# A change to a kernel

A Trainium2 kernel in raw Bass. Each change is traced through the code before it is run; then its result is given, and at the end why.

## The inputs

From the reference program:

~~~python
D_MODEL = 1024
BATCH = 1
SEQ = 512
DEPTH = 1
MEM_LEN = 256
SSM_WIDTH = 512
SSM_GROUP = 16
SSM_GROUPS = SSM_WIDTH // SSM_GROUP
SSM_STATE = 64
SSM_DT_MIN = 1e-3
SSM_DT_MAX = 1e-1
SSM_EIG_CLIP = -1e-4
N_HEADS = 16
N_KV_HEADS = 4
HEAD_DIM = 64
GQA_GROUP = N_HEADS // N_KV_HEADS
CMP_BLOCK = 32
CMP_STRIDE = 16
CMP_HIDDEN = 256
SLC_BLOCK = 64
SLC_TOP_N = 8
WINDOW = 512
Q_BLOCK = 64
SEL_BIG = 1e9
X_HEADS = 4
X_HEAD_DIM = D_MODEL // X_HEADS
D_FF = 256 * ((8 * D_MODEL + 3 * 256 - 1) // (3 * 256))
DEEPNORM_ALPHA = (2.0 * DEPTH) ** 0.25
DEEPNORM_BETA = (8.0 * DEPTH) ** -0.25
LN_EPS = 1e-5
Q_WIDTH = N_HEADS * HEAD_DIM
KV_WIDTH = 2 * N_KV_HEADS * HEAD_DIM
IN_SPLITS = (SSM_WIDTH, Q_WIDTH, KV_WIDTH, KV_WIDTH, KV_WIDTH, 3 * N_HEADS, 2 * D_MODEL)
IN_WIDTH = sum(IN_SPLITS)
kernel_name = "hybrid_s5_nsa_deepnorm_layer"
~~~

The reference program's inputs, by name, type and shape:

~~~text
x: float32 [1, 512, 1024]
mem: float32 [1, 256, 1024]
ln_emb_g: float32 [1024]
ln_emb_b: float32 [1024]
w_in: float32 [1, 1024, 5168]
ssm_a_re: float32 [1, 32, 64]
ssm_a_im: float32 [1, 32, 64]
ssm_b_re: float32 [1, 32, 64, 16]
ssm_b_im: float32 [1, 32, 64, 16]
ssm_c_re: float32 [1, 32, 16, 64]
ssm_c_im: float32 [1, 32, 16, 64]
ssm_d: float32 [1, 512]
ssm_log_dt: float32 [1, 32]
ssm_w_glu: float32 [1, 512, 512]
ssm_b_glu: float32 [1, 512]
ssm_w_out: float32 [1, 512, 1024]
cmp_pos: float32 [1, 2, 32, 64]
cmp_w1: float32 [1, 2, 2048, 256]
cmp_b1: float32 [1, 2, 256]
cmp_w2: float32 [1, 2, 256, 64]
nsa_w_out: float32 [1, 1024, 1024]
w_out: float32 [1, 1024, 1024]
ln1_g: float32 [1, 1024]
ln1_b: float32 [1, 1024]
xattn_w_q: float32 [1, 1024, 1024]
xattn_w_kv: float32 [1, 1024, 2048]
xattn_w_o: float32 [1, 1024, 1024]
ln2_g: float32 [1, 1024]
ln2_b: float32 [1, 1024]
ffn_w_in: float32 [1, 1024, 5632]
ffn_w_out: float32 [1, 2816, 1024]
ln3_g: float32 [1, 1024]
ln3_b: float32 [1, 1024]
~~~

## The kernel

This version passes the check below. Parts that the changes do not touch are left out, as marked.

~~~python
import math
from contextlib import ExitStack
import concourse.bass as bass
from concourse import mybir
ALU = mybir.AluOpType
ACT = mybir.ActivationFunctionType
AX = mybir.AxisListType
F32 = mybir.dt.float32
F32R = mybir.dt.float32r
P = 128
D = 1024
T = 512
KT = D // P
MEM = 256
NG, GC, NS = 32, 16, 64
NGP = NG // 2
CH = 8
NCH = T // CH
NH, NKV, HD = 16, 4, 64
NCMP = 31
DFF = 2816
KF = DFF // P
XH = 4
ALPHA = 2.0 ** 0.25
EPS = 1e-5
MASKED = -1e30
MAX_FLOOR = -1e25
SLOPES = [2.0 ** (-8.0 * (h + 1) / NH) for h in range(NH)]
TWO_PI = 2 * math.pi
PI_A = 6.28125
PI_B = 0.0019340515136719
PI_C = TWO_PI - PI_A - PI_B
ROUND = 1.5 * 2.0 ** 23
C_U, C_Q, C_KVC, C_KVS, C_KVW, C_GN, C_GM = 0, 512, 1536, 2048, 2560, 3072, 3120
STAGES = [("u", 4), ("kvc", 4), ("q", 8), ("k", 4), ("gmixa", 4), ("glu", 2), ("gmixb", 4), ("sso", 4), ("v", 4),
          ("gmixc", 8), ("nsa", 8), ("wx", 16),
          ("xv", 8), ("xq", 8), ("xo", 8), ("fin", 2 * KF), ("fout", KF)]
BLOCKS = {}
UNITS = 4 * NH * 2
SCORE_BANKS = (0, 1, 6)
XSCORE_BANKS, XTURN = (2, 3, 0, 1), 3
DELTA_BANK = (0, 5)
TURN, PV = 8, 10
RING = 10
O_STEP = 11
CMP_SCORE, CMP_EXP, CMP_SUM, CMP_TURN, CMP_COPY = 16, 19, 21, 25, 26
def unit(u):
    return 4 * (u // 16 % 2) + u % 16 // 4, u // 2 % 2, u % 2, 3 - u // 32
_at = 0
for _n, _c in STAGES:
    BLOCKS[_n] = _at
    _at += _c
NBLOCKS = _at
def build(nc, I, out):
    KB = 1024
    BASE = 16512
    RG = 72 * KB
    RX = 104 * KB
    RC = 202 * KB
    def at(name, shape, off, dt=F32):
        return nc.alloc_sbuf_tensor_at(name, shape, dt, offset=BASE + int(off))
    wraw = [at(f"wraw{r}", [P, 1024], r * 4 * KB) for r in range(4)]
    wlo = [at(f"wlo{r}", [P, 1024], r * 4 * KB, F32R) for r in range(4)]
    whi = [at(f"whi{s}", [P, 1024], (16 + s * 4) * KB, F32R) for s in range(2)]
    whi_ffn = whi + [at(f"whi_ffn{s}", [P, 1024], RX + (82 + 4 * s) * KB, F32R) for s in range(2)]
    hF = at("hF", [P, KT, T], 24 * KB)
    hHi = at("hHi", [P, KT, T], 40 * KB, F32R)
    hLo = at("hLo", [P, KT, T], 56 * KB, F32R)
    G = at("G", [P, 2 * KT, T], RX)
    ident = at("ident", [P, P], RC)
    mean_w = at("mean_w", [P, P], RC + 512)
    alpha_w = at("alpha_w", [P, P], RC + 512)
    vecT = at("vecT", [P, 72], RC + 1024)
    ET = at("ET", [P, 2, 8, NGP], RC + 1536)
    gates = at("gates", [P, 4, 3 * NH], RC + 3072)
    cdist = at("cdist", [P, 4, 32], RC + 3840)
    c2 = RC + 4352
    slope_row = at("slope_row", [P, NH], c2)
    qscale = at("qscale", [P, 8], c2 + 1248)
    posT = at("posT", [P, 2, 16], c2 + 64)
    hidb = at("hidb", [P, 4], c2 + 192)
    Dcol = at("Dcol", [P, NG], c2 + 224)
    nmax = at("nmax", [P, 8], c2 + 352)
    sums = at("sums", [P, 2, 3, NH], c2 + 384)
    cmax = at("cmax", [P, NH], c2 + 768)
    wcmp = at("wcmp", [P, NH], c2 + 832)
# ... lines 87 to 100 left out
    LP = at("LP", [P, 2, 8, NGP], RG + 24 * KB)
    LD = at("LD", [P, 2, 8, NGP], RG + 25 * KB)
    FP = at("FP", [P, 2, 8, NGP], RG + 26 * KB)
# ... lines 104 to 113 left out
    H = at("H", [P, 2, NGP, NCH + 1], RX + 48 * KB)
    Ptmp = at("Ptmp", [P, NGP, CH, GC], RX + 48 * KB)
    UT = at("UT", [P, NG, NCH], RX + 57 * KB)
# ... lines 117 to 132 left out
    VA = at("VA", [P, 4, 512], RX + 32 * KB)
# ... lines 134 to 175 left out
    with ctx:
        def sem(name):
            return ctx.enter_context(nc.semaphore(name))
        bank = [ctx.enter_context(nc.psum_tensor(f"bank{i}", [P, 512], F32)) for i in range(8)]
        w_landed = [sem(f"w_landed{r}") for r in range(4)]
        w_hi_ready, w_lo_ready, w_used = sem("w_hi_ready"), sem("w_lo_ready"), sem("w_used")
        tile_act, tile_dve = sem("tile_act"), sem("tile_dve")
        hhi_ready, hlo_ready = sem("hhi_ready"), sem("hlo_ready")
# ... lines 184 to 230 left out
        ssum_ready = sem("ssum_ready")
        half_ready, shift_ready, delta_sum, delta_ready, dsq_ready, ctr_ready = (
            sem("half_ready"), sem("shift_ready"), sem("delta_sum"), sem("delta_ready"), sem("dsq_ready"),
            sem("ctr_ready"))
        sg_ready, sf_ready, shi_ready, slo_ready, fout_done = (
            sem("sg_ready"), sem("sf_ready"), sem("shi_ready"), sem("slo_ready"), sem("fout_done"))
        alpha_ready, row3_landed = sem("alpha_ready"), sem("row3_landed")
        var3_ready, sd3_ready, rstd3_ready, norm3_done = (
            sem("var3_ready"), sem("sd3_ready"), sem("rstd3_ready"), sem("norm3_done"))
        out_ready, out_stored = [sem("out_ready0"), sem("out_ready1")], sem("out_stored")
        block = ctx.enter_context(nc.Block())
        w_in, wX = I["w_in"][0], {k: I[k][0] for k in (
            "ssm_w_glu", "ssm_w_out", "nsa_w_out", "w_out", "xattn_w_q", "xattn_w_kv", "xattn_w_o",
            "ffn_w_in", "ffn_w_out")}
        def rows(w):
            return w.rearrange("(k p) n -> p k n", p=P)
        TA = {"kvc": 2, "q": 6, "k": 14, "gmixa": 18, "gmixb": 22, "gmixc": 26}
        TA_END = 34
        TD = {"sso": 2, "nsa": 10, "wx": 18, "xq": 34, "xo": 42, "fout": 50}
        GM = {"gmixa": 0, "gmixb": 4, "gmixc": 8}
        def hi_of(c):
            return whi_ffn[c % 4] if c >= BLOCKS["fin"] else whi[c % 2]
        def at_step(i, times, c):
            return c if i is None else i * times + c
        @block.sync
        def _(sp_):
            for a in range(4):
                sp_.dma_start(xtok[:, a, :], I["x"][0, a * P:(a + 1) * P, :]).then_inc(x_landed[a], 16)
            def load(c, i, dst, src):
                if i is not None or c >= 4:
                    sp_.wait_ge(w_used, at_step(i, 4, c - 3))
                for half in range(2):
                    sp_.dma_start(dst[half], src[half]).then_inc(w_landed[c % 4], 16)
            def by_k(c, src):
                nk = src.shape[1]
                dst = wraw[c % 4][:, :].rearrange("p (k n) -> p k n", k=nk)
                return [dst[:, 0:nk // 2], dst[:, nk // 2:nk]], [src[:, 0:nk // 2], src[:, nk // 2:nk]]
            def column_tile(c, i, w, c0):
                load(c, i, *by_k(c, rows(w)[:, :, bass.ds(c0, P)]))
            def row_tile(c, i, w, r0, c0):
                dst = [wraw[c % 4][:, 512 * e:512 * e + 512] for e in range(2)]
                load(c, i, dst, [w[bass.ds(r0, P), c0 + 512 * e:c0 + 512 * e + 512] for e in range(2)])
            def column_tiles(name, w, c0, tiles=None):
                b0 = BLOCKS[name]
                if tiles is None and dict(STAGES)[name] == 8:
                    with sp_.Fori(0, 2) as i:
                        for j in range(4):
                            column_tile(b0 + j, i, w, i * (4 * P) + (P * j + c0))
                else:
                    for t in tiles or range(dict(STAGES)[name]):
                        column_tile(b0 + t, None, w, P * t + c0)
            def row_tiles(name, w, c0):
                b0, count = BLOCKS[name], dict(STAGES)[name]
                with sp_.Fori(0, count // 4) as i:
                    for j in range(4):
                        row_tile(b0 + j, i, w, i * (4 * P) + P * j, c0)
                for t in range(count // 4 * 4, count):
                    row_tile(b0 + t, None, w, P * t, c0)
            def u_block(b):
                c = BLOCKS["u"] + b
                load(c, None, *by_k(c, rows(w_in)[:, 2 * b:2 * b + 2, C_U:C_U + 512]))
# ... lines 292 to 346 left out
            column_tiles("gmixc", w_in, C_GM + 8 * P, tiles=(2, 3, 4, 5, 6, 7))
            column_tiles("nsa", wX["nsa_w_out"], 0)
            for t in range(KT):
                column_tile(BLOCKS["wx"] + 2 * t, None, wX["w_out"], P * t)
                column_tile(BLOCKS["wx"] + 2 * t + 1, None, wX["xattn_w_kv"], P * t)
            row_tiles("xv", wX["xattn_w_kv"], D)
            column_tiles("xq", wX["xattn_w_q"], 0)
            column_tiles("xo", wX["xattn_w_o"], 0)
            with sp_.Fori(0, KF // 2) as i:
                for j in range(4):
                    column_tile(BLOCKS["fin"] + j, i, wX["ffn_w_in"], i * (2 * P) + (P * (j // 2) + DFF * (j % 2)))
            row_tiles("fout", wX["ffn_w_out"], 0)
            for a in range(4):
                for half in range(2):
                    sp_.wait_ge(out_ready[half], a + 1)
                    c = slice(512 * half, 512 * half + 512)
                    sp_.dma_start(out[0, a * P:(a + 1) * P, c], otok[a][:, c]).then_inc(out_stored, 16)
            sp_.wait_ge(out_stored, 8 * 16)
        @block.scalar
        def _(act):
            for r0, name in ((0, "ln_emb_g"), (8, "ln_emb_b"), (16, "ln1_g"), (24, "ln1_b"), (32, "ln2_g"),
                             (40, "ln2_b"), (48, "ln3_g"), (56, "ln3_b")):
                v = I[name] if name.startswith("ln_emb") else I[name][0]
                act.dma_start(vrows[r0:r0 + 8, :], v.rearrange("(k p) -> k p", p=P)).then_inc(vec_landed, 16)
            act.dma_start(vrows[64:68, :], I["ssm_b_glu"][0].rearrange("(k p) -> k p", p=P)).then_inc(vec_landed, 16)
            act.dma_start(vrows[68:72, :], I["cmp_b1"][0].rearrange("z (k p) -> (z k) p", p=P)).then_inc(vec_landed, 16)
            act.dma_start(dl[:, :], I["ssm_d"][0].rearrange("(g c) -> g c", c=GC)).then_inc(vec_landed, 16)
            act.dma_start(posl[:, :, :], I["cmp_pos"][0].rearrange("z (r q) d -> r z (q d)", q=2)).then_inc(
                vec_landed, 16)
            def split(c, i=None):
                act.wait_ge(w_landed[c % 4], at_step(i, 32, c // 4 * 32 + 32))
                if i is not None or c >= 2:
                    act.wait_ge(w_used, at_step(i, 4, c - 3 if c >= BLOCKS["fin"] else c - 1))
                act.activation(hi_of(c)[:, :], wraw[c % 4][:, :], ACT.Copy).then_inc(w_hi_ready, 1)
            def split_ahead(name):
                b0 = BLOCKS[name] + 1
                with act.Fori(0, dict(STAGES)[name] // 4) as i:
                    for j in range(4):
                        split(b0 + j, i)
            def square(n, m):
                act.wait_ge(xc_ready, KT * (n - 1) + m + 1)
                if m >= 4:
                    act.wait_ge(ssum_ready, 6 * (n - 1) + max(m - 4, 1))
                act.activation(sq[m % 4][:, :], xc[:, m, :], ACT.Square).then_inc(sq_ready, 1)
            def delta_square(n):
                act.wait_ge(delta_ready, n)
                act.activation(hsum[:, :], bank[DELTA_BANK[n - 1]][:, :], ACT.Square).then_inc(dsq_ready, 1)
            def deviation(n):
                act.wait_ge(var_ready, n)
                act.activation(rstd[:, :], rstd[:, :], ACT.Sqrt).then_inc(sd_ready, 1)
            def o_hi(a, g):
                a.wait_ge(pv_done, 16 * (g + 1))
                a.activation(hHi[:, 4 * (g % 2):4 * (g % 2) + 4, (3 - g // 2) * P:(4 - g // 2) * P],
                             bank[4 + g % 2][:, :].rearrange("p (k n) -> p k n", k=4), ACT.Copy).then_inc(ohi_ready, 1)
            def xo_hi(a, h):
                for dt in range(2):
                    a.wait_ge(xo_done, 2 * h + dt + 1)
                    a.activation(xoHi[:, 2 * h + dt, :], bank[6 + dt][:, :], ACT.Copy).then_inc(xohi_ready, 1)
            def h_hi(a, n, m, col):
                a.wait_ge(nrm_ready, KT * (n - 1) + m + 1)
                a.activation(hHi[:, m, :], xc[:, m, :], ACT.Identity, scale=vecT[:, col + m:col + m + 1],
                             bias=vecT[:, col + 8 + m:col + 9 + m]).then_inc(hhi_ready, 1)
                a.activation(hF[:, m, :], xc[:, m, :], ACT.Identity, scale=vecT[:, col + m:col + m + 1],
                             bias=vecT[:, col + 8 + m:col + 9 + m]).then_inc(hf_ready, 1)
            act.wait_ge(var0_ready, 1)
            act.activation(rinv[:, :], rinv[:, :], ACT.Sqrt).then_inc(sd0_ready, 1)
            split(0)
            act.wait_ge(par_landed, 48)
            act.activation(araw[2][:, :, :], ldt[:, :, None].to_broadcast([NGP, 2, NS]), ACT.Exp).then_inc(dt_ready, 1)
            for k in range(KT):
                act.wait_ge(hf0_ready, k + 1)
                act.activation(hHi[:, k, :], hF[:, k, :], ACT.Copy).then_inc(hhi_ready, 1)
                if k == 3:
                    split(1)
            for ri in range(2):
                act.wait_ge(ct_turned, ri + 1)
# ... lines 423 to 427 left out
            act.activation(sp["er"][:, :], sp["er"][:, :], ACT.Exp).then_inc(mag_ready, 1)
            split(2)
            act.wait_ge(angle_ready, 1)
            act.activation(sp["s"][:, :], sp["th"][:, :], ACT.Sin).then_inc(sin_ready, 1)
            act.activation(sp["s2"][:, :], sp["th"][:, :], ACT.Sin, scale=0.5).then_inc(sin_ready, 1)
            for c in range(3, 6):
                split(c)
            act.wait_ge(w_used, BLOCKS["u"] + 4)
            for r in range(4):
                act.activation(U1[:, :, r, :], bank[2 + r][:, :].rearrange("p (g c) -> p g c", g=NG), ACT.Copy).then_inc(
                    u1_ready, 1)
            def key_tile(name, t, row, scale=None):
                c = BLOCKS[name] + t
                split(c + 2)
                act.wait_ge(w_used, c + 1)
                if scale is None:
                    act.activation(kqT[:, row + t, :], bank[t % 2][:, :], ACT.Copy).then_inc(tile_act, 1)
                else:
                    act.activation(kqT[:, row + t, :], bank[t % 2][:, :], ACT.Identity, scale=scale).then_inc(tile_act, 1)
            def gate_tile(name, t):
                c = BLOCKS[name] + t
                split(c + 2)
                act.wait_ge(w_used, c + 1)
                act.activation(G[:, GM[name] + t, :], bank[t % 2][:, :], ACT.Sigmoid).then_inc(tile_act, 1)
            for t in range(4):
# ... lines 453 to 480 left out
            for t in range(1, 4):
                gate_tile("gmixa", t)
            split(BLOCKS["glu"] + 2)
            split(BLOCKS["glu"] + 3)
            act.wait_ge(vec_ready, 1)
            act.wait_ge(w_used, BLOCKS["glu"] + 2)
            for m in range(4):
                act.activation(yF[:, m, :], bank[2 + m][:, :], ACT.Sigmoid, bias=vecT[:, 64 + m:65 + m]).then_inc(glu_sig, 1)
# ... lines 489 to 494 left out
            for b in range(4):
                split(BLOCKS["sso"] + b + 2)
            for b in range(4):
                split(BLOCKS["v"] + b + 2)
            act.wait_ge(gate_done, 1)
            act.activation(gateT, bank[6][0:3 * NH, :], ACT.Sigmoid).then_inc(gate_sig, 1)
            for j in range(4):
                act.wait_ge(hidb_ready, j + 1)
                src = bank[2 + j][:, 0:NKV * NCMP].rearrange("p (h n) -> p h n", h=NKV)
                if j < 2:
                    dst = hidK[:, j, :, 0:NCMP]
                else:
                    dst, src = hidV[:, j - 2, :, :, 0:NCMP], src[:, :, None, :].to_broadcast([P, NKV, 4, NCMP])
                act.activation(dst, src, ACT.Gelu_apprx_tanh, bias=hidb[:, j:j + 1]).then_inc(hid_ready, 1)
            gate_tile("gmixc", 0)
            gate_tile("gmixc", 1)
            def compressed_exp(qi):
                act.wait_ge(tc_ready, qi + 1)
                act.activation(Tc[:, :, :], Tc[:, :, :], ACT.Exp).then_inc(pc_ready, 1)
            compressed_exp(0)
            for t in range(2, 8):
                c = BLOCKS["gmixc"] + t
                if t < 7:
                    split(c + 2)
                act.wait_ge(w_used, c + 1)
                act.activation(G[:, GM["gmixc"] + t, :], bank[t % 2][:, :], ACT.Sigmoid).then_inc(tile_act, 1)
            for u in range(UNITS + PV):
# ... lines 522 to 525 left out
                    act.activation(Sr[u % RING][:, 0:n], Sr[u % RING][:, 0:n], ACT.Exp, bias=nmax[:, u % 8:u % 8 + 1],
                                   scale=-1.0, accum_out=sums[:, qi % 2, 1 + br, h:h + 1]).then_inc(exp_done, 1)
                if u % 32 == CMP_EXP and u // 32 < 3:
                    compressed_exp(u // 32 + 1)
                v = u - TURN
                if 0 <= v < UNITS and v % 2 == 1:
                    n = P * (unit(v)[3] + 1)
                    act.wait_ge(turned, v + 1)
                    if v >= 4:
                        act.wait_ge(pv_done, v - 3)
                    act.activation(PTr[v % 4][:, 0:n], bank[3][:, 0:n], ACT.Copy).then_inc(turned_act, 1)
                if u % 16 == O_STEP and u > 16:
                    o_hi(act, (u // 16) - 1)
            o_hi(act, 7)
            act.dma_start(memF[:, :, :], I["mem"][0].rearrange("(a p) n -> p a n", p=P)).then_inc(mem_landed, 16)
            for stage in ("nsa", "wx"):
                if stage == "wx":
                    for j in range(4):
                        act.wait_ge(mem_turned, j + 1)
                        act.activation(memHi[:, 2 * j:2 * j + 2, :], bank[2 + j][:, :].rearrange(
                            "p (k n) -> p k n", k=2), ACT.Copy).then_inc(memhi_ready, 1)
                    for j in range(16):
                        split(BLOCKS["wx"] + 1 + j)
                        for m in {10: (0, 1, 2, 3), 12: (4, 5), 14: (6,), 15: (7,)}.get(j, ()):
                            square(1, m)
                else:
                    for t in range(KT + 1):
                        if t < KT:
                            split(BLOCKS["nsa"] + t + 1)
                        if t >= 1:
                            act.wait_ge(mf_ready, t)
                            act.activation(mHi[:, t - 1, :], mF[(t - 1) % 2][:, :], ACT.Copy).then_inc(mhi_ready, 1)
            delta_square(1)
            deviation(1)
            for b in range(8):
                split(BLOCKS["xv"] + b + 1)
                if b < 4:
                    h_hi(act, 1, 2 * b, 16)
                    h_hi(act, 1, 2 * b + 1, 16)
            split_ahead("xq")
            for n in range(4 * XH):
                h, qi = n // 4, n % 4
                act.wait_ge(xmax_ready, n + 1)
                if n >= 4:
                    act.wait_ge(xt_done, n - 3)
                act.activation(xP[n % 4][:, :], bank[XSCORE_BANKS[n % 4]][:, 0:MEM], ACT.Exp, bias=xmax[:, n % 4:n % 4 + 1],
                               accum_out=xsum[:, n % 4:n % 4 + 1]).then_inc(xexp_done, 1)
                if qi == 3 and h >= 1:
                    xo_hi(act, h - 1)
            xo_hi(act, XH - 1)
            for t in range(8):
                split(BLOCKS["xo"] + t + 1)
                if t == 7:
                    split(BLOCKS["fin"] + 1)
                for m in {5: (0, 1, 2, 3), 6: (4, 5), 7: (6, 7)}.get(t, ()):
                    square(2, m)
            delta_square(2)
            deviation(2)
            split(BLOCKS["fin"] + 2)
            for m in range(KT):
                h_hi(act, 2, m, 32)
            for i, name in enumerate(("ln3_g", "ln3_b")):
                act.dma_start(row3[i][:, :], I[name][0:1, :].to_broadcast([P, D])).then_inc(row3_landed, 16)
            b0 = BLOCKS["fin"]
            def gate_split(i, t):
                split(b0 + 2 * t + 3, i)
            def hidden_hi(i, t, which):
                act.wait_ge(sf_ready, i * 2 + (t + 3))
                act.activation(sHi[:, i * 2 + t, :], sF[which][:, :], ACT.Copy).then_inc(shi_ready, 1)
            def silu(i, t):
                split(b0 + 2 * t + 4, i)
                act.wait_ge(w_used, at_step(i, 4, b0 + 2 * t + 1))
                act.wait_ge(sf_ready, at_step(i, 2, t + 1))
                act.activation(sg[t][:, :], bank[2 * t][:, :], ACT.Silu).then_inc(sg_ready, 1)
            gate_split(None, 0)
            silu(None, 0)
            gate_split(None, 1)
            hidden_hi(0, 0, 0)
            silu(None, 1)
            with act.Fori(1, KF // 2) as i:
# ... lines 606 to 610 left out
            for c in range(BLOCKS["fout"] + 3, NBLOCKS):
                split(c)
            def scale_row(a):
                act.wait_ge(rstd3_ready, a + 1)
                act.activation(otok[a][:, 0:512], otok[a][:, 0:512], ACT.Identity, scale=sd3[:, a:a + 1]).then_inc(
                    norm3_done, 1)
# ... lines 617 to 623 left out
        def _(pool):
            steps = [0]
            def link(ins):
                steps[0] += 1
                ins.then_inc(pool_step, 1)
                pool.wait_ge(pool_step, steps[0])
# ... lines 630 to 635 left out
            link(pool.affine_select(out=cdist[:, :, :], in_=cdist[:, :, :], compare_op=ALU.is_ge, fill=MASKED, base=-31,
                                    pattern=[[P, 4], [-16, 32]], channel_multiplier=1))
            def lo(c, i=None):
                pool.wait_ge(w_hi_ready, at_step(i, 4, c + 1))
                pool.tensor_tensor(wlo[c % 4][:, :], wraw[c % 4][:, :], hi_of(c)[:, :].bitcast(F32),
                                   ALU.subtract).then_inc(w_lo_ready, 1)
            def lo_range(first, end):
                with pool.Fori(0, (end - first) // 4) as i:
                    for j in range(4):
                        lo(first + j, i)
                for c in range(end - (end - first) % 4, end):
                    lo(c)
            def h_lo(m, count):
                pool.wait_ge(hhi_ready, count + m + 1)
                if count:
                    pool.wait_ge(hf_ready, count - KT + m + 1)
                pool.tensor_tensor(hLo[:, m, :], hF[:, m, :], hHi[:, m, :].bitcast(F32), ALU.subtract).then_inc(
                    hlo_ready, 1)
            lo(0)
            h_lo(0, 0)
            h_lo(1, 0)
            for b in range(1, 4):
                h_lo(2 * b, 0)
                h_lo(2 * b + 1, 0)
                lo(b)
            pool.wait_ge(h0_turned, KT)
            pool.memset(Mst[:, 0:CH - 1, :, :], 0.0).then_inc(m_zero, 1)
            lo_range(4, BLOCKS["gmixc"] + 2)
            pool.wait_ge(hid_done, 4)
            link(pool.iota(dist[:, :], [[1, T]], base=P - T, channel_multiplier=-1, allow_small_or_imprecise_dtypes=True))
            pool.affine_select(out=dist[:, :], in_=dist[:, :], compare_op=ALU.is_ge, fill=MASKED, base=T - P,
                               pattern=[[-1, T]], channel_multiplier=1).then_inc(dist_ready, 1)
            lo_range(BLOCKS["gmixc"] + 2, BLOCKS["nsa"] + 1)
            for u in range(UNITS):
                m, br, e, qi = unit(u)
                h, n = 2 * m + e, P * (qi + 1)
                pool.wait_ge(winv_ready, u // 2 + 1)
                pool.tensor_scalar(Sr[u % RING][:, 0:n], Sr[u % RING][:, 0:n], winv[:, u // 2 % 4, e:e + 1],
                                   gates[:, qi, 3 * h + 1 + br:3 * h + 2 + br], ALU.mult, ALU.mult).then_inc(scaled, 1)
            lo(BLOCKS["nsa"] + 1)
            lo_range(BLOCKS["nsa"] + 2, BLOCKS["fin"])
            lo(BLOCKS["fin"])
            lo(BLOCKS["fin"] + 1)
            lo(BLOCKS["fin"] + 2)
            for m in range(KT):
                h_lo(m, 16)
            lo(BLOCKS["fin"] + 3)
            lo_range(BLOCKS["fin"] + 4, NBLOCKS)
            for a in range(4):
                pool.wait_ge(norm3_done, a + 1)
                pool.tensor_tensor(otok[a][:, 0:512], otok[a][:, 0:512], row3[1][:, 0:512], ALU.add).then_inc(
                    out_ready[0], 1)
        @block.vector
        def _(dve):
            steps = [0]
            def link(ins):
                steps[0] += 1
                ins.then_inc(dve_step, 1)
                dve.wait_ge(dve_step, steps[0])
            def tt(o, a, b, op):
                return dve.tensor_tensor(o, a, b, op)
            dve.memset(nmax[:, :], 0.0).then_inc(tile_act, 2)
            dve.memset(cmax[:, :], 0.0).then_inc(tile_dve, 2)
# ... lines 699 to 760 left out
            def cmul(dst, d0, n, a, a0, y):
                x = [a[:, ri, a0:a0 + n, :] for ri in range(2)]
                y = [part[:, None, :].to_broadcast([P, n, NGP]) for part in y]
                tt(cm[0][:, 0:n, :], x[0], y[0], ALU.mult)
                tt(cm[1][:, 0:n, :], x[1], y[1], ALU.mult)
                tt(cm[2][:, 0:n, :], x[0], y[1], ALU.mult)
                link(tt(cm[3][:, 0:n, :], x[1], y[0], ALU.mult))
                tt(dst[:, 0, d0:d0 + n, :], cm[0][:, 0:n, :], cm[1][:, 0:n, :], ALU.subtract)
                link(tt(dst[:, 1, d0:d0 + n, :], cm[2][:, 0:n, :], cm[3][:, 0:n, :], ALU.add))
            def power(t, i):
                return t[:, 0, i, :], t[:, 1, i, :]
# ... lines 772 to 822 left out
            def advance(c1, c0, n, e):
                def col(c):
                    return H[:, :, :, c:c + 8 * (n - 1) + 1:8]
                cur, prev = col(c1), col(c0)
                er = ET[:, 0, e, :][:, None, :, None].to_broadcast([P, 2, NGP, n])
                ei = ET[:, 1, e, :][:, :, None].to_broadcast([P, NGP, n])
                tt(st1[:, :, :, 0:n], prev, er, ALU.mult)
                tt(st2[:, 0, :, 0:n], prev[:, 1], ei, ALU.mult)
                link(tt(st2[:, 1, :, 0:n], prev[:, 0], ei, ALU.mult))
                link(tt(cur, cur, st1[:, :, :, 0:n], ALU.add))
                tt(cur[:, 0], cur[:, 0], st2[:, 0, :, 0:n], ALU.subtract)
                link(tt(cur[:, 1], cur[:, 1], st2[:, 1, :, 0:n], ALU.add))
# ... lines 835 to 868 left out
            for t in range(KT):
                if t % 2:
                    dve.wait_ge(w_used, BLOCKS["sso"] + t // 2 + 1)
                else:
                    dve.wait_ge(sso_tile, t // 2 + 1)
# ... lines 874 to 879 left out
            dve.tensor_copy(Xc[:, :, NKV, 0:32:2], posT[:, :, :]).then_inc(pos_ready, 1)
            dve.wait_ge(w_used, BLOCKS["v"] + 4)
            for a in range(4):
                dve.tensor_copy(VA[:, a, :], bank[2 + a][:, :]).then_inc(v_ready, 1)
# ... lines 884 to 905 left out
            def o_lo(g):
                dve.wait_ge(ohi_ready, g + 1)
                dst = slice(4 * (g % 2), 4 * (g % 2) + 4), slice((3 - g // 2) * P, (4 - g // 2) * P)
                tt(hLo[:, dst[0], dst[1]], bank[4 + g % 2][:, :].rearrange("p (k n) -> p k n", k=4),
                   hHi[:, dst[0], dst[1]].bitcast(F32), ALU.subtract).then_inc(olo_ready, 1)
            def compressed_scores(qi):
                dve.wait_ge(cscore_done, qi + 1)
                if qi >= 1:
                    dve.wait_ge(cturned, qi)
                link(tt(Tc[:, :, :], bank[7][:, :].rearrange("p (h n) -> p h n", h=NH),
                        cdist[:, 3 - qi, None, :].to_broadcast([P, NH, 32]), ALU.add))
                link(dve.tensor_reduce(cmax[:, :], Tc[:, :, :], AX.X, ALU.max))
                link(dve.tensor_scalar(cmax[:, :], cmax[:, :], MAX_FLOOR, None, ALU.max))
                link(tt(Tc[:, :, :], Tc[:, :, :], cmax[:, :, None].to_broadcast([P, NH, 32]), ALU.subtract))
                tt(Tc[:, :, :], Tc[:, :, :], slope_row[:, :, None].to_broadcast([P, NH, 32]), ALU.mult).then_inc(
                    tc_ready, 1)
            def compressed_sums(qi):
                dve.wait_ge(pc_ready, qi + 1)
                link(dve.tensor_reduce(wcmp[:, :], Tc[:, :, :], AX.X, ALU.add))
                link(dve.tensor_scalar(wcmp[:, :], wcmp[:, :], 1e-30, None, ALU.max))
                link(dve.reciprocal(wcmp[:, :], wcmp[:, :]))
                if qi == 0:
                    dve.wait_ge(gate_ready, 1)
                link(tt(wcmp[:, :], wcmp[:, :], gates[:, 3 - qi, 0:3 * NH:3], ALU.mult))
                tt(Tc[:, :, :], Tc[:, :, :], wcmp[:, :, None].to_broadcast([P, NH, 32]), ALU.mult).then_inc(csum_ready, 1)
            def compressed_copy(qi):
                dve.wait_ge(cturned, qi + 1)
                if qi >= 2:
                    dve.wait_ge(pv_done, 32 * (qi - 1))
                dve.tensor_copy(PTc[qi % 2][:, :, :], bank[7][:, :].rearrange("p (h n) -> p h n", h=NKV)).then_inc(ptc_ready, 1)
# ... lines 936 to 974 left out
            with dve.Fori(0, 4) as i:
                for s in range(2):
                    dve.wait_ge(w_used, i * 2 + (b0 + s + 1))
                    tt(mF[s][:, :], bank[s][:, :], G[:, i * 2 + (s + KT), :], ALU.mult).then_inc(tile_dve, 1)
                    dve.wait_ge(tile_dve, i * 2 + (TD["nsa"] + s + 1))
                    tt(mF[s][:, :], mF[s][:, :], G[:, i * 2 + s, :], ALU.add).then_inc(mf_ready, 1)
                    dve.wait_ge(mhi_ready, i * 2 + (s + 1))
# ... lines 982 to 987 left out
            def residual(n, t, c, after):
                dve.wait_ge(w_used, c + 1)
                dve.scalar_tensor_tensor(out=hF[:, t, :], in0=hF[:, t, :], scalar=ALPHA, in1=bank[t % 2][:, :],
                                         op0=ALU.mult, op1=ALU.add).then_inc(tile_dve, 1)
                three, six = 3 * (n - 1), 6 * (n - 1)
                if t in (1, 2, 3):
                    dve.wait_ge(tile_dve, after)
                    if t >= 2:
                        dve.wait_ge(half_ready, three + t - 1)
                    tt(hsum[:, :], hsum[:, :] if t >= 2 else hF[:, 0, :], hF[:, t, :], ALU.add).then_inc(half_ready, 1)
                if t == 4:
                    dve.wait_ge(shift_ready, n)
# ... lines 1000 to 1004 left out
                if t >= 5:
                    dve.wait_ge(xc_ready, KT * (n - 1) + t + 1)
                    if t >= 6:
                        dve.wait_ge(delta_sum, three + t - 5)
                    tt(hsum[:, :], hsum[:, :] if t >= 6 else xc[:, 4, :], xc[:, t, :], ALU.add).then_inc(delta_sum, 1)
                for m in {5: (1, 2, 3), 6: (4, 5, 6)}.get(t, ()):
                    dve.wait_ge(sq_ready, KT * (n - 1) + m + 1)
                    if m >= 2:
                        dve.wait_ge(ssum_ready, six + m - 1)
                    tt(ssum[:, :], ssum[:, :] if m >= 2 else sq[0][:, :], sq[m % 4][:, :], ALU.add).then_inc(ssum_ready, 1)
            def shifted(m):
                dve.scalar_tensor_tensor(out=xc[:, m, :], in0=bank[6][:, :], scalar=-2.0, in1=hF[:, m, :],
                                         op0=ALU.mult, op1=ALU.add).then_inc(xc_ready, 1)
            def normalize(n, between):
                def recentre(m):
                    tt(xc[:, m, :], xc[:, m, :], bank[DELTA_BANK[n - 1]][:, :], ALU.subtract).then_inc(ctr_ready, 1)
# ... lines 1021 to 1034 left out
            def stream_lo(m):
                dve.wait_ge(hf_ready, m + 1)
                dve.wait_ge(hhi_ready, KT + m + 1)
                tt(hLo[:, m, :], hF[:, m, :], hHi[:, m, :].bitcast(F32), ALU.subtract).then_inc(hlo_ready, 1)
            b0 = BLOCKS["wx"]
            for t in range(KT):
                residual(1, t, b0 + 2 * t, TD["wx"] + 2 * t + 1)
                dve.wait_ge(w_used, b0 + 2 * t + 2)
                dve.tensor_copy(kxT[:, t, :], bank[2 + t % 2][:, 0:MEM]).then_inc(tile_dve, 1)
            normalize(1, lambda m: stream_lo(m - 2) if m >= 2 else None)
            for m in (6, 7):
                stream_lo(m)
            dve.wait_ge(w_used, BLOCKS["xv"] + 8)
            for a in range(2):
                for half in range(2):
# ... lines 1050 to 1052 left out
            with dve.Fori(0, 4) as i:
                for s in range(2):
                    dve.wait_ge(w_used, i * 2 + (b0 + s + 1))
                    dve.tensor_scalar(qx[:, i * 2 + s, :], bank[s][:, :], (D // XH) ** -0.5, None, ALU.mult).then_inc(
                        tile_dve, 1)
            def xo_lo(h):
                for dt in range(2):
                    dve.wait_ge(xohi_ready, 2 * h + dt + 1)
                    tt(xoLo[:, 2 * h + dt, :], bank[6 + dt][:, :], xoHi[:, 2 * h + dt, :].bitcast(F32),
                       ALU.subtract).then_inc(xolo_ready, 1)
            NX = 4 * XH
            for n in range(NX + XTURN + 1):
# ... lines 1065 to 1082 left out
                if n % 4 == 3 and n >= 7:
                    xo_lo(n // 4 - 1)
            b0 = BLOCKS["xo"]
            for t in range(KT):
                residual(2, t, b0 + t, TD["xo"] + t + 1)
            normalize(2, lambda m: None)
            dve.tensor_scalar(alpha_w[:, :], ident[:, :], ALPHA, None, ALU.mult).then_inc(alpha_ready, 1)
            b0 = BLOCKS["fin"]
            with dve.Fori(0, KF // 2) as i:
                for t in range(2):
                    dve.wait_ge(w_used, i * 4 + (b0 + 2 * t + 2))
                    dve.wait_ge(sg_ready, i * 2 + (t + 1))
                    tt(sF[t][:, :], sg[t][:, :], bank[2 * t + 1][:, :], ALU.mult).then_inc(sf_ready, 1)
# ... lines 1096 to 1110 left out
                link(last)
                dve.wait_ge(sd3_ready, a + 1)
                dve.reciprocal(sd3[:, a:a + 1], sd3[:, a:a + 1]).then_inc(rstd3_ready, 1)
                dve.wait_ge(rstd3_ready, a + 1)
                second = otok[a][:, 512:1024]
                dve.scalar_tensor_tensor(out=second, in0=second, scalar=sd3[:, a:a + 1], in1=row3[1][:, 512:1024],
                                         op0=ALU.mult, op1=ALU.add).then_inc(out_ready[1], 1)
        @block.tensor
        def _(pe):
            def mm(o, w, a, start, stop):
                return pe.matmul(o, w, a, start=start, stop=stop)
            def mm3(o, w_hi, w_lo, a_hi, a_lo, start, stop):
                mm(o, w_hi, a_hi, start, False)
                mm(o, w_hi, a_lo, False, False)
                return mm(o, w_lo, a_hi, False, stop)
            def dense_tile(c, bk, a_hi, a_lo, i=None, n=T, made=None):
                pe.wait_ge(w_lo_ready, at_step(i, 4, c + 1))
                for k in range(KT):
                    if made:
                        pe.wait_ge(*made(k))
                    w = slice(P * k, P * k + P)
                    last = mm3(bank[bk][:, 0:n], whi[c % 2][:, w], wlo[c % 4][:, w], a_hi[:, k, :], a_lo[:, k, :],
                               k == 0, k == KT - 1)
                last.then_inc(w_used, 1)
            def tile_stage(name, a_hi, a_lo, freed, base, n=T, made=None, after={}):
                b0, count = BLOCKS[name], dict(STAGES)[name]
                def tile(i, t):
                    pe.wait_ge(freed, at_step(i, 4, base + t - 1))
                    dense_tile(b0 + t, t % 2, a_hi, a_lo, i, n, made if t == 0 else None)
                if after:
                    for t in range(count):
                        tile(None, t)
                        if t in after:
                            after[t]()
                else:
                    with pe.Fori(0, count // 4) as i:
                        for t in range(4):
                            tile(i, t)
            def front_tile(name, t):
                pe.wait_ge(tile_act, TA[name] + t - 1)
                dense_tile(BLOCKS[name] + t, t % 2, hHi, hLo)
            pe.wait_ge(ident_ready, 1)
            pe.wait_ge(vec_landed, 16 * 12)
# ... lines 1154 to 1181 left out
            for b in range(4):
                hi, lo = whi[(BLOCKS["u"] + b) % 2], wlo[(BLOCKS["u"] + b) % 4]
                pe.wait_ge(w_lo_ready, BLOCKS["u"] + b + 1)
                for kk in range(2):
# ... lines 1186 to 1188 left out
                    for r in range(4):
                        a_hi, a_lo = hHi[:, k, r:T:4], hLo[:, k, r:T:4]
                        last = mm3(bank[2 + r][:, :], a_hi, a_lo, hi[:, w], lo[:, w], k == 0, k == KT - 1)
                last.then_inc(w_used, 1)
            pe.wait_ge(ct_ready, 2)
            for t in range(4):
# ... lines 1195 to 1236 left out
                def y_out(gp, e):
                    return bank[2 + 2 * (q % 2) + e][64 * e:64 * e + 64, P * (gp % 4):P * (gp % 4) + P]
# ... lines 1239 to 1258 left out
            for b in range(2):
                hi, lo = whi[(BLOCKS["glu"] + b) % 2], wlo[(BLOCKS["glu"] + b) % 4]
                pe.wait_ge(w_lo_ready, BLOCKS["glu"] + b + 1)
                for kk in range(2):
                    for m in range(4):
                        w = slice(512 * kk + P * m, 512 * kk + P * m + P)
                        k = 2 * b + kk
                        last = mm3(bank[2 + m][:, :], hi[:, w], lo[:, w], gHi[:, k, :], gLo[:, k, :],
                                   k == 0, k == 3)
                last.then_inc(w_used, 1)
            for t in range(4):
                front_tile("gmixb", t)
            pe.wait_ge(ylo_ready, 4)
            pe.wait_ge(tile_act, TA["gmixb"] + 4)
            for t in range(KT):
# ... lines 1274 to 1278 left out
                for k in range(4):
                    w = slice(256 * k + P * (t % 2), 256 * k + P * (t % 2) + P)
                    last = mm3(bank[t % 2][:, :], hi[:, w], lo[:, w], yHi[:, k, :], yLo[:, k, :], k == 0, k == 3)
                last.then_inc(w_used if t % 2 else sso_tile, 1)
            for b in range(4):
                hi, lo = whi[(BLOCKS["v"] + b) % 2], wlo[(BLOCKS["v"] + b) % 4]
                pe.wait_ge(w_lo_ready, BLOCKS["v"] + b + 1)
                for kk in range(2):
                    k = 2 * b + kk
                    w = slice(512 * kk, 512 * kk + 512)
                    for a in range(4):
                        tok = slice(P * a, P * a + P)
                        last = mm3(bank[2 + a][:, :], hHi[:, k, tok], hLo[:, k, tok], hi[:, w], lo[:, w],
                                   k == 0, k == KT - 1)
                last.then_inc(w_used, 1)
            pe.wait_ge(wg_landed, 16)
            for k in range(KT):
# ... lines 1296 to 1326 left out
            def compressed_scores(qi):
                if qi >= 1:
                    pe.wait_ge(ptc_ready, qi)
                for m in range(8):
                    last = mm(bank[7][:, 64 * m:64 * m + 64], qT[:, m, P * (3 - qi):P * (3 - qi) + P], kcT[:, m // 2, :, :], True, True)
                last.then_inc(cscore_done, 1)
            def compressed_turn(qi):
                pe.wait_ge(csum_ready, qi + 1)
                for kv in range(NKV):
                    last = pe.transpose(bank[7][:, P * kv:P * kv + P], Tc[:, 4 * kv:4 * kv + 4, :].rearrange(
                        "p h n -> p (h n)"), ident[:, :])
                last.then_inc(cturned, 1)
# ... lines 1339 to 1348 left out
            for u in range(UNITS + PV):
# ... lines 1350 to 1363 left out
                if 0 <= v < UNITS:
                    qi = unit(v)[3]
                    pe.wait_ge(scaled, v + 1)
                    if v >= 2:
                        pe.wait_ge(turned_act if v % 2 else turned_dve, v // 2)
                    for kt in range(qi + 1):
                        last = pe.transpose(bank[2 + v % 2][:, P * kt:P * kt + P], Sr[v % RING][:, P * kt:P * kt + P],
# ... lines 1371 to 1373 left out
                if 0 <= w < UNITS and w % 2 == 1:
# ... lines 1375 to 1390 left out
                    last.then_inc(pv_done, 2)
            tile_stage("nsa", hHi, hLo, tile_dve, TD["nsa"], made=lambda k: (olo_ready, 7 + k // 4))
            pe.wait_ge(mem_landed, 16)
            for j in range(4):
# ... lines 1395 to 1400 left out
            def shift(n):
                pe.wait_ge(pool_const, 1)
                pe.wait_ge(half_ready, 3 * n)
                mm(bank[6][:, :], mean_w[:, :], hsum[:, :], True, True).then_inc(shift_ready, 1)
            def variance(n):
                pe.wait_ge(ssum_ready, 6 * n)
                mm(bank[7][:, :], mean_w[:, :], ssum[:, :], True, False)
                pe.wait_ge(delta_sum, 3 * n)
                mm(bank[DELTA_BANK[n - 1]][:, :], mean_w[:, :], hsum[:, :], True, True).then_inc(delta_ready, 1)
                pe.wait_ge(sq_ready, KT * n)
                mm(bank[7][:, :], mean_w[:, :], sq[3][:, :], False, True).then_inc(var_done, 1)
            b0 = BLOCKS["wx"]
            for t in range(KT):
                pe.wait_ge(tile_dve, TD["wx"] + (2 * t - 3 if t >= 2 else t - 1))
                dense_tile(b0 + 2 * t, t % 2, mHi, mLo, made=(lambda k: (mlo_ready, k + 1)) if t == 0 else None)
                if t == 4:
                    shift(1)
                if t >= 2:
                    pe.wait_ge(tile_dve, TD["wx"] + 2 * t - 2)
                else:
                    pe.wait_ge(memlo_ready, 4)
                dense_tile(b0 + 2 * t + 1, 2 + t % 2, memHi, memLo, n=MEM)
            variance(1)
            pe.wait_ge(tile_dve, TD["xq"])
            for k in range(KT):
                hi, lo = whi[(BLOCKS["xv"] + k) % 2], wlo[(BLOCKS["xv"] + k) % 4]
                pe.wait_ge(w_lo_ready, BLOCKS["xv"] + k + 1)
                for a in range(2):
                    tok = slice(P * a, P * a + P)
                    for half in range(2):
                        w = slice(512 * half, 512 * half + 512)
                        last = mm3(bank[2 + 2 * a + half][:, :], memHi[:, k, tok], memLo[:, k, tok], hi[:, w],
                                   lo[:, w], k == 0, k == KT - 1)
                last.then_inc(w_used, 1)
            pe.wait_ge(ctr_ready, KT)
            tile_stage("xq", hHi, hLo, tile_dve, TD["xq"], made=lambda k: (hlo_ready, KT + k + 1))
            pe.wait_ge(xv_ready, 1)
            pe.wait_ge(tile_dve, TD["xo"])
            NX = 4 * XH
            for n in range(NX + XTURN + 1):
                if n < NX:
                    h, qi = n // 4, n % 4
                    if n >= 4:
                        pe.wait_ge(xexp_done, n - 3)
                    for kk in range(2):
                        last = mm(bank[XSCORE_BANKS[n % 4]][:, 0:MEM], qx[:, 2 * h + kk, P * qi:P * qi + P], kxT[:, 2 * h + kk, :],
                                  kk == 0, kk == 1)
# ... lines 1448 to 1457 left out
                if n % 4 == 3 and n >= 7:
# ... lines 1459 to 1463 left out
                    for dt in range(2):
# ... lines 1465 to 1467 left out
                        last.then_inc(xo_done, 1)
            tile_stage("xo", xoHi, xoLo, tile_dve, TD["xo"], made=lambda k: (xolo_ready, k + 1),
                       after={4: lambda: shift(2)})
            variance(2)
            b0 = BLOCKS["fin"]
            def gate_up(i, t):
                pe.wait_ge(sf_ready, i * 2 + (t + 1))
                for s in range(2):
                    c = b0 + 2 * t + s
                    pe.wait_ge(w_lo_ready, i * 4 + (c + 1))
                    for k in range(KT):
                        w = slice(P * k, P * k + P)
                        last = mm3(bank[2 * t + s][:, :], hi_of(c)[:, w], wlo[c % 4][:, w], hHi[:, k, :], hLo[:, k, :],
                                   k == 0, k == KT - 1)
                    last.then_inc(w_used, 1)
            for k in range(KT):
                w = slice(P * k, P * k + P)
                pe.wait_ge(hhi_ready, 2 * KT + k + 1)
                for s in range(2):
                    pe.wait_ge(w_lo_ready, b0 + s + 1)
                    mm(bank[s][:, :], hi_of(b0 + s)[:, w], hHi[:, k, :], k == 0, False)
                    mm(bank[s][:, :], wlo[(b0 + s) % 4][:, w], hHi[:, k, :], False, False)
            for s in range(2):
                for k in range(KT):
                    pe.wait_ge(hlo_ready, 2 * KT + k + 1)
                    last = mm(bank[s][:, :], hi_of(b0 + s)[:, P * k:P * k + P], hLo[:, k, :], False, k == KT - 1)
                last.then_inc(w_used, 1)
            gate_up(0, 1)
            with pe.Fori(1, KF // 2) as i:
# ... lines 1497 to 1509 left out
            def down(k, a, half, stop=False):
                c = b0 + k
                tok, w = slice(P * a, P * a + P), slice(512 * half, 512 * half + 512)
                return mm3(bank[2 * a + half][:, :], sHi[:, k, tok], sLo[:, k, tok], hi_of(c)[:, w], wlo[c % 4][:, w],
                           False, stop)
            for k in range(KF - 2):
                pe.wait_ge(w_lo_ready, b0 + k + 1)
                for a in range(4):
                    for half in range(2):
                        last = down(k, a, half)
                last.then_inc(w_used, 1)
            pe.wait_ge(w_lo_ready, NBLOCKS)
            for a in range(4):
# ... lines 1523 to 1525 left out
_INS = ['x', 'mem', 'ln_emb_g', 'ln_emb_b', 'w_in', 'ssm_a_re', 'ssm_a_im', 'ssm_b_re', 'ssm_b_im', 'ssm_c_re',
# ... lines 1527 to 1529 left out
def kernel(**inputs):
# ... lines 1531 to 1535 left out
    for name in _INS:
        a = np.ascontiguousarray(inputs[name])
        arrays[f"in_{name}"] = a
        tensors[name] = nc.dram_tensor(f"in_{name}", a.shape, mybir.dt.from_np(a.dtype), kind="ExternalInput").ap()
    out = nc.dram_tensor("out_0", (1, T, D), F32, kind="ExternalOutput").ap()
# ... lines 1541 to 1544 left out
~~~

## The check

Each version is built for the chip and then run in the instruction-level simulator with its race detector on. The run must end, and the outputs must be finite and agree with the reference within bounds. A version can fail by a data race, a semaphore race, a deadlock, NaN or inf, wrong values, a read of memory that it has not written, or a refusal by the build. The simulator fills memory that was never written with NaN and refuses most reads of bytes that still belong to an earlier tile.

## Change 1, to the kernel above

~~~diff
--- before.py
+++ after.py
@@ -51,6 +51,7 @@
     BLOCKS[_n] = _at
     _at += _c
 NBLOCKS = _at
+FOUR_FROM = BLOCKS["wx"] + 2
 def build(nc, I, out):
     KB = 1024
     BASE = 16512
@@ -62,7 +63,7 @@
     wraw = [at(f"wraw{r}", [P, 1024], r * 4 * KB) for r in range(4)]
     wlo = [at(f"wlo{r}", [P, 1024], r * 4 * KB, F32R) for r in range(4)]
     whi = [at(f"whi{s}", [P, 1024], (16 + s * 4) * KB, F32R) for s in range(2)]
-    whi_ffn = whi + [at(f"whi_ffn{s}", [P, 1024], RX + (82 + 4 * s) * KB, F32R) for s in range(2)]
+    whi_late = whi + [at(f"whi{2 + s}", [P, 1024], RX + (74 + 4 * s) * KB, F32R) for s in range(2)]
     hF = at("hF", [P, KT, T], 24 * KB)
     hHi = at("hHi", [P, KT, T], 40 * KB, F32R)
     hLo = at("hLo", [P, KT, T], 56 * KB, F32R)
@@ -249,7 +250,7 @@
         TD = {"sso": 2, "nsa": 10, "wx": 18, "xq": 34, "xo": 42, "fout": 50}
         GM = {"gmixa": 0, "gmixb": 4, "gmixc": 8}
         def hi_of(c):
-            return whi_ffn[c % 4] if c >= BLOCKS["fin"] else whi[c % 2]
+            return whi_late[c % 4] if c >= FOUR_FROM else whi[c % 2]
         def at_step(i, times, c):
             return c if i is None else i * times + c
         @block.sync
@@ -376,10 +377,10 @@
             def split(c, i=None):
                 act.wait_ge(w_landed[c % 4], at_step(i, 32, c // 4 * 32 + 32))
                 if i is not None or c >= 2:
-                    act.wait_ge(w_used, at_step(i, 4, c - 3 if c >= BLOCKS["fin"] else c - 1))
+                    act.wait_ge(w_used, at_step(i, 4, c - 3 if c >= FOUR_FROM + 2 else c - 1))
                 act.activation(hi_of(c)[:, :], wraw[c % 4][:, :], ACT.Copy).then_inc(w_hi_ready, 1)
             def split_ahead(name):
-                b0 = BLOCKS[name] + 1
+                b0 = BLOCKS[name] + 3
                 with act.Fori(0, dict(STAGES)[name] // 4) as i:
                     for j in range(4):
                         split(b0 + j, i)
@@ -544,9 +545,11 @@
                         act.wait_ge(mem_turned, j + 1)
                         act.activation(memHi[:, 2 * j:2 * j + 2, :], bank[2 + j][:, :].rearrange(
                             "p (k n) -> p k n", k=2), ACT.Copy).then_inc(memhi_ready, 1)
-                    for j in range(16):
+                    for j in range(3):
                         split(BLOCKS["wx"] + 1 + j)
-                        for m in {10: (0, 1, 2, 3), 12: (4, 5), 14: (6,), 15: (7,)}.get(j, ()):
+                    for j in range(15):
+                        split(BLOCKS["wx"] + 4 + j)
+                        for m in {9: (0, 1, 2, 3), 11: (4, 5), 13: (6,), 14: (7,)}.get(j, ()):
                             square(1, m)
                 else:
                     for t in range(KT + 1):
@@ -558,7 +561,7 @@
             delta_square(1)
             deviation(1)
             for b in range(8):
-                split(BLOCKS["xv"] + b + 1)
+                split(BLOCKS["xv"] + b + 3)
                 if b < 4:
                     h_hi(act, 1, 2 * b, 16)
                     h_hi(act, 1, 2 * b + 1, 16)
@@ -574,14 +577,11 @@
                     xo_hi(act, h - 1)
             xo_hi(act, XH - 1)
             for t in range(8):
-                split(BLOCKS["xo"] + t + 1)
-                if t == 7:
-                    split(BLOCKS["fin"] + 1)
+                split(BLOCKS["xo"] + t + 3)
                 for m in {5: (0, 1, 2, 3), 6: (4, 5), 7: (6, 7)}.get(t, ()):
                     square(2, m)
             delta_square(2)
             deviation(2)
-            split(BLOCKS["fin"] + 2)
             for m in range(KT):
                 h_hi(act, 2, m, 32)
             for i, name in enumerate(("ln3_g", "ln3_b")):
@@ -1129,7 +1129,7 @@
                     if made:
                         pe.wait_ge(*made(k))
                     w = slice(P * k, P * k + P)
-                    last = mm3(bank[bk][:, 0:n], whi[c % 2][:, w], wlo[c % 4][:, w], a_hi[:, k, :], a_lo[:, k, :],
+                    last = mm3(bank[bk][:, 0:n], hi_of(c)[:, w], wlo[c % 4][:, w], a_hi[:, k, :], a_lo[:, k, :],
                                k == 0, k == KT - 1)
                 last.then_inc(w_used, 1)
             def tile_stage(name, a_hi, a_lo, freed, base, n=T, made=None, after={}):
@@ -1423,7 +1423,7 @@
             variance(1)
             pe.wait_ge(tile_dve, TD["xq"])
             for k in range(KT):
-                hi, lo = whi[(BLOCKS["xv"] + k) % 2], wlo[(BLOCKS["xv"] + k) % 4]
+                hi, lo = hi_of(BLOCKS["xv"] + k), wlo[(BLOCKS["xv"] + k) % 4]
                 pe.wait_ge(w_lo_ready, BLOCKS["xv"] + k + 1)
                 for a in range(2):
                     tok = slice(P * a, P * a + P)
~~~

### Trace

1. The diff, hunk by hunk.
   - `FOUR_FROM = BLOCKS["wx"] + 2`: a new build-time constant.
   - `whi_ffn` becomes `whi_late`: `whi[0]`, `whi[1]` and two 4 KiB tiles, now at RX+74 KiB and RX+78 KiB instead of RX+82 and RX+86.
   - `hi_of(c)` turns to four tiles, indexed `c % 4`, from `FOUR_FROM` instead of from `fin`.
   - `split` waits for `w_used` at `c - 3` from `FOUR_FROM + 2`; `split_ahead` starts at block +3.
   - The wx, xv and xo split sequences move two blocks further ahead; three separate splits in or after xo are removed.
   - `dense_tile` and the xv loop on the tensor engine read `hi_of(...)` instead of `whi[c % 2]`.

2. Block numbers by adding STAGES: u 0, kvc 4, q 8, k 16, gmixa 20, glu 24, gmixb 26, sso 30, v 34, gmixc 38, nsa 46, wx 54, xv 70, xq 78, xo 86, fin 94, fout 138, end 160. `FOUR_FROM` is therefore 56, and 56 % 4 is 0. Blocks 56, 57, 58 and 59 use `whi[0]`, `whi[1]`, `whi2` and `whi3`; 60 returns to `whi[0]`.

3. Does the ScalarE queue still split every block once and in order? In wx, `range(3)` gives 55, 56, 57 and `range(15)` gives 58 to 72. The xv loop gives 73 to 80. `split_ahead("xq")` starts at 81 and makes two trips of four: 81 to 88. The xo loop gives 89 to 96. `gate_split(None, 0)` then takes 94 + 3 = 97. No block is skipped or repeated; the removed splits of 95 and 96 are covered by t = 6 and 7.

4. Is a high tile overwritten while the tensor engine still needs it? `w_used` reaches c + 1 when block c has been consumed. Split 56 waits for 55, so block 54 has left `whi[0]`. Split 57 waits for 56, so block 55 has left `whi[1]`. Split 58 waits for 55 and writes a fresh tile; split 60 waits for 57, meaning block 56 is done. Mid-run, split 81 + 4i waits for 78 + 4i, i.e. block 77 + 4i, the last holder of the same slot. Against the tensor engine's reads these distances hold.

5. Could the longer lead stall the squares? Square 0 follows split 67, which waits for `w_used` 64; formerly it followed split 65, whose wait was also 64. The later pairs give 69→66, 71→68 and 72→69, the same thresholds as the old 67, 69 and 70. In xo, t = 7 splits 96 and waits for 93, which is block 92, tile 6. Residual 6 waits for square 6, which comes after that split, but block 92 does not wait for residual 6: `tile_stage` asks for `TD["xo"] + 5` before tile 6. No cycle appears there.

6. Do the tensor engine's build-time indices survive its loops? nsa runs `dense_tile` with c = 46 to 49 and i = 0, 1; the real blocks are 46 to 53, all below 56. xq uses c = 78 to 81 with real blocks 78 to 85, all above 56, and steps of four keep `c % 4`. wx, xv and xo are unrolled. These references are right.

7. `hi_of` has another reader: Pool's `lo(c, i)`, which computes `wraw[c % 4] - hi_of(c)` into `wlo[c % 4]`. Its call for this range is unchanged: `lo_range(BLOCKS["nsa"] + 2, BLOCKS["fin"])`, so first = 48 and end = 94. It makes 11 trips of `lo(first + j, i)`, covering real blocks 48 to 91, then 92 and 93 unrolled. Inside the `Fori`, c is the Python value 48, 49, 50 or 51. Does `hi_of` see the real block there? It gets only c; `i` enters only through `at_step` in the wait. All four values are below 56, so the body is fixed to `whi[0]`, `whi[1]`, `whi[0]`, `whi[1]`.

8. Trips by hand. i = 0 and 1 cover blocks 48 to 55: right. i = 2 waits for `w_hi_ready` 57, 58, 59, 60 for blocks 56 to 59. Blocks 56 and 57 read `whi[0]` and `whi[1]`: right. Block 58 reads `whi[0]`, while split 58 wrote `whi2`; block 59 reads `whi[1]` in place of `whi3`. The middle and last trips repeat this for 62, 63, up to 90, 91. Block 92 and 93 are unrolled and read the correct tiles.

9. What orders Pool's read of `whi[0]` for block 58 against the next writer of that tile, split 60? Split 60 waits for `w_landed[0]` for block 60 and for `w_used` 57. The load of block 60 waits for `w_used` 57 as well. That count comes from the tensor engine finishing block 56, which waited for `w_lo_ready` 57, the low part of block 56 only. Low part 58 raises `w_lo_ready` to 59, which block 56 does not ask for. ScalarE and GpSimd are independent streams joined only by semaphores, as the Trainium skill's architecture page states. Thus the read for block 58 and the ScalarE write of split 60 touch the same 4 KiB with nothing between them. Blocks 59 and 61 do the same on `whi[1]`.

10. The values are also wrong whichever access comes first: if block 56's high part is still in `whi[0]`, `wlo[2]` becomes w58 minus the high part of w56, and block 58's product (the third output tile of `w_out`) is far off. This would show at the output check.

11. Do the moved tiles at RX+74 to RX+82 KiB meet another live buffer in wx to xo? The printed layout has `H`, `Ptmp` and `UT` from RX+48 and RX+57, which are state-space buffers; the attention and cross-attention layout is left out, so this stays undecided.

12. Weighing: the split sequence, the `w_used` distances and the tensor-engine reads hold. The Pool loop is the fault: its operand was fixed at build time from blocks 48 to 51, while it runs across the switch at 56. It yields an unordered read and write of `whi[0]` and `whi[1]` as well as wrong low parts. The missing order holds in every schedule and is met at split 60, before outputs are compared, so the forecast is a data race, with wrong values as the second possibility.

Verdict before the run: it fails with a data race (chance of passing: 3 in 100).

### Result

The version failed with a data race.

~~~text
RaceCondition: Single-core race (core 0)
WRITE(whi0_57) without proper synchronization with prior op READ(whi0_57) which is Pool instruction #208, but this WRITE is only synchronized with Pool instructions through #206.
Prior Instruction I-2529 :  PL TensorTensor wait:S[w_hi_ready]>=R[Pool_tmp_2526] out=[dt.float32r@wlo2_55_set:[[1024, 128], [1, 1024]]] in=[dt.float32@wraw2_51_set:[[1024, 128], [1, 1024]], dt.float32@whi0_57_set:[[1024, 128], [1, 1024]]] op=AluOpType.subtract  update:S[w_lo_ready]++1
Current Instruction I-1721 : ACT Activation wait:S[w_used]>=57 out=[dt.float32r@whi0_57_set:[[1024, 128], [1, 1024]]] in=[dt.float32@wraw0_49_set:[[1024, 128], [1, 1024]], 0, 1, 0] func=ActivationFunctionType.Copy  update:S[w_hi_ready]++1
~~~

## Trying a fix

Steps 7 to 9 found it: `lo_range` fixes `hi_of(48)` to `hi_of(51)` for blocks 48 to 91. The message's READ of `whi0_57`, with `wlo2_55` and `wraw2_51`, is block 58; the WRITE, waiting for `w_used` 57, is split 60. The range must break at `FOUR_FROM`.

~~~diff
--- before.py
+++ after.py
@@ -674,5 +674,6 @@
                                    gates[:, qi, 3 * h + 1 + br:3 * h + 2 + br], ALU.mult, ALU.mult).then_inc(scaled, 1)
             lo(BLOCKS["nsa"] + 1)
-            lo_range(BLOCKS["nsa"] + 2, BLOCKS["fin"])
+            lo_range(BLOCKS["nsa"] + 2, FOUR_FROM)
+            lo_range(FOUR_FROM, BLOCKS["fin"])
             lo(BLOCKS["fin"])
             lo(BLOCKS["fin"] + 1)
~~~

The first range makes two trips over 48 to 55 with two tiles; the second makes nine trips over 56 to 91 with four, then 92 and 93 unrolled. Each low part reads its own high tile, and split c waits for block c - 4, which needed that low part. Counts and order of `w_lo_ready` stay the same. The open risk is the moved tiles at RX+74 to RX+82 KiB, whose former users are not printed; the race may have hidden an overlap. Chance of passing: 80 in 100.

The patched version passed the check.

The run confirms the patch in the simulator (it was not run on a chip): the race is gone, and no fault showed at the moved tiles. It cures the fault: each low part reads its own block's high tile, no wait is added, and the change keeps its whole lead. "The range must break at `FOUR_FROM`" is too strong: unrolled `lo(c)` calls would also hand `hi_of` the real block.

## Why change 1 failed

The deciding rule comes from the code: inside a `Fori` a tile picked by a Python index is fixed while the body is built, and only what is written with `i` moves from trip to trip. A tile choice made from the Python index must therefore give the same tile for block c and block c + 4 in all trips of this loop. Before the change, `whi[c % 2]` did so for blocks 48 to 91, and split 60 waited for `w_used` 59, that is, for block 58 and its low part. A chip would be harmed too: even without an overlap in time, the low part of block 58 subtracts another block's high part.

The trace in hindsight. The forecast was right, by the right cause. Steps 7 to 9 decided it, naming the pair of block 58's low part and split 60. One false step: step 1 says "three separate splits in or after xo are removed", but two are, `split(BLOCKS["fin"] + 1)` and `split(BLOCKS["fin"] + 2)`; step 3 already names just 95 and 96. The wrong low parts of step 10 follow from the code, though the run stopped at the race before comparing values; the patched version does not have them. Step 11 rested on left-out layout: the patched version keeps the new tiles' place and passed, so the check found no clash there.

To carry over. When a buffer choice by block number changes at a threshold or gets a longer period, check every loop whose operands are fixed from its first trip's Python index, on every engine, for trips that cross the threshold and for a period that does not divide the number of blocks in a trip.
